# A change to a kernel

A Trainium2 kernel in Tile. Each change is traced through the code before it is run; then its result is given, and at the end why.

## The inputs

From the reference program:

~~~python
D_MODEL = 1024
BATCH = 1
SEQ = 2048
DEPTH = 2
D_MIX = D_MODEL
DN_HEADS = 4
DN_DK = 128
DN_DV = 128
DN_CONV = 4
DN_CHUNK = 64
DN_WIDTH = DN_HEADS * DN_DV
DN_KEY_WIDTH = DN_HEADS * DN_DK
GLA_HEADS = 4
GLA_DK = 64
GLA_DV = 128
GLA_GATE_RANK = 16
GLA_TAU = 16.0
GLA_CHUNK = 16
GLA_WIDTH = GLA_HEADS * GLA_DV
GLA_KEY_WIDTH = GLA_HEADS * GLA_DK
IN_SIZES = (DN_KEY_WIDTH, DN_KEY_WIDTH, DN_WIDTH,
            DN_WIDTH,
            DN_HEADS, DN_HEADS,
            GLA_KEY_WIDTH, GLA_KEY_WIDTH, GLA_WIDTH,
            GLA_WIDTH,
            GLA_GATE_RANK)
D_IN_PROJ = 3 * 512 + 512 + 4 + 4 + 256 + 256 + 512 + 512 + 16
DEEPNORM_ALPHA = (2.0 * DEPTH) ** 0.25
DEEPNORM_BETA = (8.0 * DEPTH) ** -0.25
NORM_EPS = 1e-6
kernel_name = "hymba_style_gdn_gla_deepnorm"
_drawn_inputs = setup_inputs
def setup_inputs(seed: int = 0) -> dict:
    key = jax.random.key(seed)
    ks = jax.random.split(key, 12)
    f32 = jnp.float32
    x = jax.random.normal(ks[0], (BATCH, SEQ, D_MODEL), f32)
    col_scale = jnp.concatenate([
        jnp.ones((2 * DN_KEY_WIDTH,), f32),
        jnp.full((DN_WIDTH,), DEEPNORM_BETA, f32),
        jnp.ones((DN_WIDTH + 2 * DN_HEADS + 2 * GLA_KEY_WIDTH,), f32),
        jnp.full((GLA_WIDTH,), DEEPNORM_BETA, f32),
        jnp.ones((GLA_WIDTH + GLA_GATE_RANK,), f32)])
    w_in = jax.random.normal(ks[1], (DEPTH, D_MODEL, D_IN_PROJ), f32) * (D_MODEL ** -0.5) * col_scale
    conv_w = jax.random.normal(ks[2], (DEPTH, DN_CONV, DN_KEY_WIDTH * 2 + DN_WIDTH), f32) * (DN_CONV ** -0.5)
    dn_a_log = jnp.log(jax.random.uniform(ks[3], (DEPTH, DN_HEADS), f32, 1.0, 16.0))
    dt = jnp.exp(jax.random.uniform(ks[4], (DEPTH, DN_HEADS), f32, math.log(1e-3), math.log(1e-1)))
    dn_dt_bias = dt + jnp.log(-jnp.expm1(-dt))
    gla_gate_w2 = jax.random.normal(ks[5], (DEPTH, GLA_GATE_RANK, GLA_KEY_WIDTH), f32) * (GLA_GATE_RANK ** -0.5)
    gla_gate_b = 0.1 * jax.random.normal(ks[6], (DEPTH, GLA_KEY_WIDTH), f32)
    dn_norm_g = 1.0 + 0.02 * jax.random.normal(ks[7], (DEPTH, DN_DV), f32)
    gla_norm_g = 1.0 + 0.02 * jax.random.normal(ks[8], (DEPTH, GLA_DV), f32)
    w_out = jax.random.normal(ks[9], (DEPTH, D_MIX, D_MODEL), f32) * (D_MIX ** -0.5) * DEEPNORM_BETA
    ln_g = 1.0 + 0.02 * jax.random.normal(ks[10], (DEPTH, D_MODEL), f32)
    ln_b = 0.02 * jax.random.normal(ks[11], (DEPTH, D_MODEL), f32)
    return {"x": x, "w_in": w_in, "conv_w": conv_w, "dn_a_log": dn_a_log,
            "dn_dt_bias": dn_dt_bias, "gla_gate_w2": gla_gate_w2, "gla_gate_b": gla_gate_b,
            "dn_norm_g": dn_norm_g, "gla_norm_g": gla_norm_g, "w_out": w_out,
            "ln_g": ln_g, "ln_b": ln_b}
def setup_inputs(seed=0):
    import zlib
    import numpy as np
    out = dict(_drawn_inputs(seed))
    spreads = {}
    factors = {'gla_gate_b': 5.837, 'dn_norm_g': 8.0, 'gla_norm_g': 8.0}
    for name, (base, spread) in spreads.items():
        noise = np.random.default_rng([zlib.crc32(name.encode()), seed]).standard_normal(out[name].shape)
        drawn = base * np.exp(spread * noise) if base else spread * noise
        out[name] = __import__('jax').numpy.asarray(drawn.astype(out[name].dtype))
    for name, factor in factors.items():
        out[name] = (out[name] * factor).astype(out[name].dtype)
    return out
~~~

## The kernel

This version passes the check below. Parts that the changes do not touch are left out, as marked.

~~~python
import math
from contextlib import ExitStack
from functools import partial
import concourse.bass as bass
import concourse.tile as tile
from concourse import mybir
from concourse._compat import with_exitstack
F32 = mybir.dt.float32
F32R = mybir.dt.float32r
U8 = mybir.dt.uint8
AF = mybir.ActivationFunctionType
ALU = mybir.AluOpType
AX = mybir.AxisListType
PSUM = bass.MemoryType.PSUM
DRAM = bass.MemoryType.DRAM
P = 128
D = 1024
KT = D // P
BLK = 512
NC = BLK // P
HALF = 1024
NB = HALF // BLK
NCH = HALF // P
EPS = 1e-6
TAU = 16.0
Q0, K0, V0, Z0, B0, GQ0, GK0, GV0, GZ0, GR0 = 0, 512, 1024, 1536, 2048, 2056, 2312, 2568, 3080, 3592
SLOTS = {"xt": 4, "wh": 3, "wl": 3, "wr": 2, "oT": 10, "kT": 3, "kd": 3, "dec": 2, "U": 2, "Nn": 2, "lf": 2, "g4": 4,
         "qT": 2, "vb": 2, "raw": 2, "y": 3, "o": 2, "cc": 4, "ncc": 2, "sk": 2, "rk": 4, "sqq": 2, "ssd": 2, "rsd": 2,
         "ssq": 2, "rs": 2, "edec": 2, "bst": 2, "bmv": 2, "rst": 2, "nb": 2, "U32": 2}
BANKS = {"pj": 2, "tr": 3, "ch": 2, "mg": 1}
LEVELS_BLOCK = (64, 32, 16)
LEVELS_MASK = (8, 4, 2, 1)
@with_exitstack
def hymba_trunk(ctx: ExitStack, tc, x, w_in, conv_w, dn_a_log, dn_dt_bias, gla_gate_w2, gla_gate_b,
# ... lines 35 to 40 left out
    cp = ctx.enter_context(tc.tile_pool(name="cp", bufs=1))
    sb = ctx.enter_context(tc.tile_pool(name="sb", bufs=2))
    ps = ctx.enter_context(tc.tile_pool(name="ps", bufs=2, space=PSUM))
    dr = ctx.enter_context(tc.tile_pool(name="dr", bufs=2, space=DRAM))
    uid = [0]
    def T(shape, tag, dt=F32):
        uid[0] += 1
        return sb.tile(shape, dt, tag=tag, name=f"{tag}_{uid[0]}", bufs=SLOTS.get(tag, 1))
    def PS(shape, tag):
        uid[0] += 1
        return ps.tile(shape, F32, tag=tag, name=f"{tag}_{uid[0]}", bufs=BANKS[tag])
    def C(shape, name, dt=F32):
        return cp.tile(shape, dt, tag=name, name=name)
    def small(w, tag):
        return T([P, w], tag)
    ident = C([P, P], "ident")
    tri = C([P, P], "tri")
    strict = C([P, P], "strict")
    ones = C([P, P], "ones")
# ... lines 60 to 66 left out
    mhalf = C([P, 8], "mhalf")
# ... lines 68 to 74 left out
    lmask = {}
# ... lines 76 to 89 left out
        lmask[s] = m
# ... lines 91 to 105 left out
    qpad = [C([P, NC, 2, 64], f"qpad{i}") for i in range(2)]
    for t in qpad:
        nc.gpsimd.memset(t, 0.0)
    cw = C([P, 48], "cw")
    cwh = C([P, 48], "cwh")
    gd = C([P, 1], "gd")
# ... lines 112 to 120 left out
    def bc(ap, n):
        return ap.unsqueeze(2).to_broadcast([ap.shape[0], ap.shape[1], n])
    def load_w(src, n_k, width_parts, k0=0):
        raw = T([P, n_k, sum(w for _, w in width_parts)], "wr")
        o = 0
        for c0, w in width_parts:
            nc.sync.dma_start(raw[:, :, o:o + w],
                              src[k0 * P:(k0 + n_k) * P, c0:c0 + w].rearrange("(k p) c -> p k c", p=P))
            o += w
        hi = T([P, n_k, o], "wh", F32R)
        nc.scalar.copy(hi, raw)
        lo = T([P, n_k, o], "wl", F32R)
        nc.vector.tensor_tensor(out=lo, in0=raw, in1=hi.bitcast(F32), op=ALU.subtract)
        return hi, lo
    def load_group(l, c0):
        return load_w(w_in[l], KT, [(c0, P)])
    later, anchor, tables = [], [], []
    def issue_after(ins, prev):
        tc.add_manual_dep(ins.ins, prev.ins.name,
                          mybir.DependencyInfo(mybir.DependencyClass.NoSync, mybir.DependencyReason.DATA),
                          reason="order")
    def run_later():
        while later:
            later.pop(0)()
    def proj_group(w, xtb):
        hi, lo = w
        xh, xl = xtb
        acc = PS([P, BLK], "pj")
        for k in range(KT):
            nc.tensor.matmul(acc, hi[:, k, :], xh[:, k, :], start=(k == 0), stop=False)
            nc.tensor.matmul(acc, hi[:, k, :], xl[:, k, :], start=False, stop=False)
        for k in range(KT):
            nc.tensor.matmul(acc, lo[:, k, :], xh[:, k, :], start=False, stop=(k == KT - 1))
        return acc
    def load_row(src, t):
        row = T([P, D], "g4")
        nc.sync.dma_start(row, src[t:t + P, :])
        return row
    def prep_xt(rows):
        hi = T([P, KT, BLK], "xt", F32R)
        lo = T([P, KT, BLK], "xt", F32R)
# ... lines 162 to 172 left out
    def layer_params(l):
        nc.gpsimd.memset(halo, 0.0)
        cwr = T([48, P], "Tb")
        nc.sync.dma_start(cwr, conv_w[l].rearrange("k (g p) -> (k g) p", p=P))
        pt = PS([P, 48], "tr")
        nc.tensor.transpose(pt, cwr, ident[:48, :48])
        nc.vector.tensor_copy(cw, pt)
        nc.vector.tensor_scalar(out=cwh, in0=cw, scalar1=0.5, scalar2=None, op0=ALU.mult)
        nc.sync.dma_start(gd, dn_norm_g[l].rearrange("(p o) -> p o", o=1))
        nc.sync.dma_start(gg, gla_norm_g[l].rearrange("(p o) -> p o", o=1))
        raw = T([50, 256], "Y")
        w2, bias = gla_gate_w2[l], gla_gate_b[l].rearrange("(o e) -> o e", o=1)
        for r, w in ((0, w2), (16, bias), (17, w2), (33, bias), (34, w2)):
# ... lines 186 to 194 left out
        nc.vector.tensor_scalar(out=nega, in0=nega, scalar1=-1.0, scalar2=None, op0=ALU.mult)
    def load_v(l, p, with_small, between=lambda: None):
        parts = [(GV0 + 256 * p, 256)]
        if with_small:
            parts += [(GR0, 16), (B0, 8)]
        ws = []
        for k0, n in (((0, 3), (3, 3), (6, 2)) if with_small else ((0, 4), (4, 4))):
            h, lo = load_w(w_in[l], n, parts, k0)
            between()
            ws += [(h[:, i, :], lo[:, i, :]) for i in range(n)]
        return ws
    def proj_v(ws, xtb, b, sm):
        wd = ws[0][0].shape[-1]
        v = T([P, NC, 256], "g4")
# ... lines 209 to 221 left out
    def dn_gates(sm):
        W = NCH * 4
# ... lines 224 to 234 left out
        nc.scalar.activation(e, e, AF.Exp, scale=-1.0)
# ... lines 236 to 250 left out
        row = T([W, P], "Tb")
        nc.vector.tensor_copy(row, pr)
        grow = dr.tile([NCH, 4, P], F32, tag="gr", name=f"gr_{uid[0]}", bufs=2)
        nc.sync.dma_start(grow.rearrange("c h t -> (c h) t"), row)
        return (beta, eg), (ngc, grow)
    def dn_decay(cums, n, decd):
        ngc, grow = cums
        h, b = divmod(n, NB)
        d = T([P, NC, P], "dec")
        nc.sync.dma_start(d, grow[b * NC:(b + 1) * NC, h, :].unsqueeze(0).to_broadcast([P, NC, P]))
        nc.gpsimd.affine_select(out=d, in_=d, pattern=[[0, NC], [1, P]], base=0, channel_multiplier=-1,
                                compare_op=ALU.is_ge, fill=-1e30)
        for c in range(NC):
            i = (b * NC + c) * 4 + h
            r = nc.scalar.activation(d[:, c, :], d[:, c, :], AF.Exp, bias=ngc[:, i:i + 1])
            if n == 0 and c == 0:
                issue_after(r, anchor[-1])
        nc.sync.dma_start(decd[n].rearrange("p (c t) -> p c t", c=NC), d)
    def gla_split(sm):
        hi, lo, gr = sm[:, :, 0:16], sm[:, :, 17:33], sm[:, :, 34:50]
        nc.scalar.copy(hi.bitcast(F32R), gr)
        nc.vector.tensor_tensor(out=lo, in0=gr, in1=hi, op=ALU.subtract)
        nc.vector.tensor_copy(gr, hi)
    def gla_gates(sm, p, b):
        pt = PS([50, NC, P], "tr")
# ... lines 276 to 282 left out
        nc.scalar.activation(a, pz, AF.Abs)
        issue_after(nc.scalar.activation(a, a, AF.Exp, scale=-1.0), tables[-1])
        nc.scalar.activation(a, a, AF.Ln, bias=1.0)
        nc.vector.scalar_tensor_tensor(out=a, in0=pz, scalar=0.0, in1=a, op0=ALU.min, op1=ALU.subtract)
        B = T([P, BLK], "lf")
        for c in range(NC):
            cs = slice(c * P, (c + 1) * P)
            nc.vector.tensor_tensor_scan(out=B[:, cs], data0=ones, data1=a[:, cs], initial=0.0,
                                         op0=ALU.mult, op1=ALU.add)
        return B
    def finish_head(o, gain):
        pt = PS([P, NC, P], "ch")
        for c in range(NC):
            tc.keep_in_program_order(nc.tensor.transpose(pt[:, c, :], o[:, c, :], ident))
        oT = T([P, BLK], "oT")
        nc.scalar.activation(oT, pt.rearrange("p c t -> p (c t)"), AF.Copy, scale=gain)
        return oT
    def gla_qk(pq, pk):
        qT = T([P, BLK], "qT")
        kT = T([P, BLK], "kT")
        nc.scalar.activation(qT, pq, AF.Copy, scale=0.125)
        nc.scalar.copy(kT, pk)
        return qT, kT
    def gla_block(p, qk, B, v, S):
        it = 1.0 / TAU
        qT, kT = qk
        B3 = B.rearrange("p (c t) -> p c t", c=NC)
        QE = T([P, BLK], "vb")
        EB = T([P, BLK], "y")
        anchor.append(nc.scalar.activation(EB, B, AF.Exp, scale=it))
        nc.vector.tensor_tensor(out=QE, in0=qT, in1=EB, op=ALU.mult)
        edec = small(NC, "edec")
        nc.vector.tensor_copy(edec, EB.rearrange("p (c t) -> p c t", c=NC)[:, :, P - 1])
        A = T([P, NC, 2, P], "g4")
        nc.gpsimd.memset(A, 0.0)
        banks = [PS([P, BLK], "tr") for _ in range(2)]
        d32 = [t[:, 0:256].rearrange("p (k c i) -> p k c i", k=2, c=NC) for t in banks]
        d64 = [t[0:64, 256:512].rearrange("p (c i) -> p c i", c=NC) for t in banks]
        for c in range(NC):
            for h in range(2):
                for j in range(0, P, 32):
                    r, cs = slice(64 * h, 64 * h + 64), slice(c * P + j, c * P + j + 32)
                    nc.tensor.matmul(d32[h][j:j + 32, 0, c, :], kT[r, cs], qT[r, cs], start=True, stop=True)
        def level(s):
            n = BLK // (2 * s)
            w = T([P, 515], "raw")[:, 0:BLK]
            w3 = w.rearrange("p (n t) -> p n t", n=n)
            Bn = B.rearrange("p (n t) -> p n t", n=n)
            nc.vector.tensor_tensor(out=w3, in0=Bn, in1=Bn[:, :, s - 1:s].to_broadcast([P, n, 2 * s]),
                                    op=ALU.subtract)
            nc.scalar.activation(w3[:, :, 0:s], w3[:, :, 0:s], AF.Exp, scale=-it)
            nc.scalar.activation(w3[:, :, s:], w3[:, :, s:], AF.Exp, scale=it)
            lv = T([P, BLK], "y")
            l3 = lv.rearrange("p (n t) -> p n t", n=n)
            nc.vector.tensor_tensor(out=l3[:, :, 0:s], in0=w3[:, :, 0:s],
                                    in1=kT.rearrange("p (n t) -> p n t", n=n)[:, :, 0:s], op=ALU.mult)
            nc.vector.tensor_tensor(out=l3[:, :, s:], in0=w3[:, :, s:],
                                    in1=qT.rearrange("p (n t) -> p n t", n=n)[:, :, s:], op=ALU.mult)
            return lv
        for s in LEVELS_BLOCK:
            lv = level(s)
            for c in range(NC):
                for h in range(2):
                    r = slice(64 * h, 64 * h + 64)
                    for j in range(0, P, 2 * s):
                        dst = (d64[h][:, c, :] if s == 64 else d32[h][j:j + s, 1, c, :] if s == 32
                               else d32[h][j:j + s, 0, c, s:])
                        nc.tensor.matmul(dst, lv[r, c * P + j:c * P + j + s], lv[r, c * P + j + s:c * P + j + 2 * s],
                                         start=True, stop=True)
        run_later()
        Ad = T([P, NC, 2, 32], "Y")
        for h in range(2):
            nc.scalar.copy(A[0:64, :, h, 64:128], d64[h])
            for j in (0, 64):
                nc.scalar.copy(A[j:j + 32, :, h, j + 32:j + 64], d32[h][j:j + 32, 1])
            nc.vector.tensor_tensor(out=Ad[:, :, h, :], in0=d32[h][:, 0], in1=m0.unsqueeze(1).to_broadcast([P, NC, 32]),
                                    op=ALU.mult)
        for s in LEVELS_MASK:
            n = BLK // (2 * s)
            q3 = qT.rearrange("p (n t) -> p n t", n=n)[:, :, s:]
            Bn = B.rearrange("p (n t) -> p n t", n=n)
            w = T([P, 515], "raw")[:, 0:BLK]
            if s > 1:
                w3 = w.rearrange("p (n t) -> p n t", n=n)
                nc.vector.tensor_tensor(out=w3, in0=Bn, in1=Bn[:, :, s - 1:s].to_broadcast([P, n, 2 * s]),
                                        op=ALU.subtract)
                nc.scalar.activation(w3[:, :, 0:s], w3[:, :, 0:s], AF.Exp, scale=-it)
                nc.scalar.activation(w3[:, :, s:], w3[:, :, s:], AF.Exp, scale=it)
                e3 = w3[:, :, s:]
                nc.vector.tensor_tensor(out=w3[:, :, 0:s], in0=w3[:, :, 0:s],
                                        in1=kT.rearrange("p (n t) -> p n t", n=n)[:, :, 0:s], op=ALU.mult)
                left = w
            else:
                e3 = w[:, 0:n].unsqueeze(2)
                nc.vector.tensor_tensor(out=e3, in0=Bn[:, :, 1:2], in1=Bn[:, :, 0:1], op=ALU.subtract)
                nc.scalar.activation(e3, e3, AF.Exp, scale=it)
                left = kT
            qp = qpad[s in (8, 2)]
            for h in range(2):
                r = slice(64 * h, 64 * h + 64)
                dst = qp[r, :, h, :].rearrange("p c (n s) -> p c n s", s=s)
                c4 = lambda t: t[r].rearrange("p (c n) s -> p c n s", c=NC)
                nc.vector.tensor_tensor(out=dst, in0=c4(e3), in1=c4(q3), op=ALU.mult)
            pl = PS([P, NC, 2, 16], "tr")
            for c in range(NC):
                for j in range(0, P, 32):
                    nc.tensor.matmul(pl[j:j + 32, c, :, :], left[:, c * P + j:c * P + j + 32],
                                     qp[:, c, :, j // 2:j // 2 + 16], start=True, stop=True)
            dst = Ad.rearrange("p c h (n t) -> p (c h) n t", t=2 * s)[:, :, :, s:]
            msk = lmask[s].rearrange("p (n s) -> p n s", s=s).unsqueeze(1).to_broadcast([P, 2 * NC, 16 // s, s])
            nc.vector.copy_predicated(dst, msk, pl.rearrange("p c h (n s) -> p (c h) n s", s=s))
        for j in range(0, P, 32):
            copy = nc.vector.tensor_copy if j % 64 else nc.scalar.copy
            copy(A[j:j + 32, :, :, j:j + 32], Ad[j:j + 32])
        KE = T([P, 515], "raw")[:, 0:BLK]
        nc.vector.tensor_tensor(out=KE.rearrange("p (c t) -> p c t", c=NC),
                                in0=B3[:, :, P - 1:P].to_broadcast([P, NC, P]), in1=B3, op=ALU.subtract)
        nc.scalar.activation(KE, KE, AF.Exp, scale=it)
        nc.vector.tensor_tensor(out=KE, in0=KE, in1=kT, op=ALU.mult)
        pt = PS([P, NC, P], "tr")
        for c in range(NC):
            nc.tensor.transpose(pt[:, c, :], KE[:, c * P:(c + 1) * P], ident)
        kend = T([P, NC, P], "kd")
        nc.scalar.copy(kend, pt)
        os_ = [T([P, NC, P], "o") for _ in range(2)]
        ssq = small(2 * NC, "ssq")
        for c in range(NC):
            cs = slice(c * P, (c + 1) * P)
            pn = PS([P, P], "mg")
            for h in range(2):
                r = slice(64 * h, 64 * h + 64)
                po = PS([P, P], "ch")
                nc.tensor.matmul(po, A[:, c, h, :], v[:, c, h * P:(h + 1) * P], start=True, stop=False)
                nc.tensor.matmul(po, QE[r, cs], S[r, :], start=False, stop=True)
                nc.scalar.activation(T([P, P], "sq", mybir.dt.bfloat16), po, AF.Square, scale=P ** -0.5, accum_out=ssq[:, 2 * c + h:2 * c + h + 1])
                nc.vector.tensor_copy(os_[h][:, c, :], po)
                nc.tensor.matmul(pn[r, :], kend[:, c, r], v[:, c, h * P:(h + 1) * P], start=True, stop=True)
            nc.vector.scalar_tensor_tensor(out=S, in0=S, scalar=edec[:, c:c + 1], in1=pn, op0=ALU.mult, op1=ALU.add)
            s2 = ssq[:, 2 * c:2 * c + 2]
            nc.vector.tensor_scalar(out=s2, in0=s2, scalar1=EPS, scalar2=None, op0=ALU.add)
            nc.gpsimd.tensor_tensor(out=s2, in0=s2, in1=mhalf[:, 0:2], op=ALU.pow)
            for h in range(2):
                nc.scalar.activation(os_[h][:, c, :], os_[h][:, c, :], AF.Copy, scale=ssq[:, 2 * c + h:2 * c + h + 1])
        return [(os_[h], gg) for h in range(2)]
    def conv_silu(acc, grp, dst_tag, by_tanh=False):
        raw = T([P, 515], "raw")
        nc.gpsimd.tensor_copy(raw[:, 0:3], halo[:, grp, :])
        nc.scalar.copy(raw[:, 3:515], acc)
        nc.gpsimd.tensor_copy(halo[:, grp, :], raw[:, 512:515])
        w = cwh if by_tanh else cw
        y = T([P, BLK], "y")
        nc.scalar.activation(y, acc, AF.Copy, scale=w[:, 36 + grp:37 + grp])
        for k in (2, 1, 0):
            nc.vector.scalar_tensor_tensor(out=y, in0=raw[:, k:k + BLK], scalar=w[:, 12 * k + grp:12 * k + grp + 1],
                                           in1=y, op0=ALU.mult, op1=ALU.add)
        dst = T([P, BLK], dst_tag)
        if by_tanh:
            nc.scalar.activation(dst, y, AF.Tanh)
            nc.vector.scalar_tensor_tensor(out=dst, in0=dst, scalar=1.0, in1=y, op0=ALU.add, op1=ALU.mult)
        else:
            nc.scalar.activation(dst, y, AF.Silu)
        return dst
    def transpose4(src):
        pt = PS([P, NC, P], "tr")
        for c in range(NC):
            nc.tensor.transpose(pt[:, c, :], src[:, c * P:(c + 1) * P], ident)
        return pt
    def sumsq4(pt, dst):
        for c in range(NC):
            nc.scalar.activation(T([P, P], "sq", mybir.dt.bfloat16), pt[:, c, :], AF.Square, accum_out=dst[:, c:c + 1])
    def diag4(Nb):
        return bass.AP(Nb.tensor, Nb.offset, [Nb.ap[0], (4 * 32 + 4, 8), (32, 4), (1, 4)])
    def dn_cols(gates, h, b):
        beta, eg = gates
        hs = lambda t: t.rearrange("p (c h) -> p c h", h=4)[:, b * NC:(b + 1) * NC, h]
        return hs(beta), eg.rearrange("p f (c h) -> p f c h", h=4)[:, :, b * NC:(b + 1) * NC, h]
    def dn_keys(l, h, b, wk, xtb, gates, decd):
        beta, eg = dn_cols(gates, h, b)
        dec = T([P, NC, P], "dec")
        nc.sync.dma_start(dec, decd[h * NB + b].rearrange("p (c t) -> p c t", c=NC))
        kT = conv_silu(proj_group(wk, xtb), 4 + h, "kT", h == 0 and b == 0)
        pt = transpose4(kT)
        sk = small(NC, "sk")
        sumsq4(pt, sk)
        nc.vector.tensor_scalar(out=sk, in0=sk, scalar1=EPS, scalar2=None, op0=ALU.add)
        kd = T([P, NC, P], "kd")
        nc.vector.tensor_tensor(out=kd, in0=pt, in1=bc(eg[:, 1], P), op=ALU.mult)
# ... lines 470 to 480 left out
        Nn = T([P, NC, P], "Nn")
# ... lines 482 to 491 left out
        nd = dr.tile([NC, P, 32], F32, tag="nd", name=f"nd_{l}_{h}_{b}_{uid[0]}", bufs=3)
# ... lines 493 to 495 left out
        V = T([P, 8, 4, 4], "V")
        nc.vector.tensor_copy(V, diag4(Nb))
        nc.gpsimd.memset(V.rearrange("p n j i -> p n (j i)")[:, :, 0:16:5], 1.0)
        t8 = T([P, 8, 2], "t8")
        def axpy(dst, a, m, w):
            nc.vector.tensor_tensor(out=t8[:, :, 0:w], in0=a, in1=m, op=ALU.mult)
            nc.vector.tensor_tensor(out=dst, in0=dst, in1=t8[:, :, 0:w], op=ALU.add)
# ... lines 503 to 507 left out
        for n in range(8):
            w, t4 = 4 * n, tinit[:, :, 4 * n:4 * n + 4]
            if n:
# ... lines 511 to 513 left out
                R = T([P, 4, 4], "R")
                nc.vector.tensor_reduce(R, tmp, axis=AX.X, op=ALU.add)
                nc.vector.tensor_tensor(out=R, in0=R, in1=t4, op=ALU.add)
            else:
                R = t4
# ... lines 519 to 523 left out
        ud = dr.tile([NC, 4, 8, 4, 32], F32, tag="ud", name=f"ud_{l}_{h}_{b}_{uid[0]}", bufs=3)
# ... lines 525 to 528 left out
    def dn_merge(keys):
        kT, kd, dec, cc, rk, Nn, U32 = keys
        U = T([P, NC, P], "U")
# ... lines 532 to 540 left out
        py = PS([P, NC, 32], "mg")
# ... lines 542 to 545 left out
        Y = T([P, NC, 64], "Y")[:, :, 0:32]
# ... lines 547 to 557 left out
        py = PS([P, NC, 64], "mg")
# ... lines 559 to 567 left out
    def dn_rest(h, b, wv, wq, xtb, gates, keys, S):
        kT, kd, dec, cc, rk = keys[0:5]
        _, eg = dn_cols(gates, h, b)
        pt = transpose4(conv_silu(proj_group(wv, xtb), 8 + h, "y"))
        vb = T([P, NC, P], "vb")
        nc.vector.tensor_tensor(out=vb, in0=pt, in1=bc(rk, P), op=ALU.mult)
        qT = conv_silu(proj_group(wq, xtb), h, "qT")
# ... lines 575 to 578 left out
        at = T([P, NC, P], "at")
# ... lines 580 to 584 left out
        U = dn_merge(keys)
        o = T([P, NC, P], "o")
        ssq = small(NC, "ssd")
        def scale_o(c):
            tc.keep_in_program_order(
                nc.scalar.activation(o[:, c, :], o[:, c, :], AF.Copy, scale=ssq[:, c:c + 1]))
        for c in range(NC):
# ... lines 592 to 616 left out
            s1 = ssq[:, c:c + 1]
            nc.vector.tensor_tensor(out=s1, in0=s1, in1=sq_[:, c:c + 1], op=ALU.add)
            nc.gpsimd.tensor_tensor(out=s1, in0=s1, in1=mhalf[:, 0:1], op=ALU.pow)
        scale_o(NC - 1)
        return o, gd
    def gate(w, xtb, get, by_tanh=False):
        acc = proj_group(w, xtb)
        oT = get()
        y = T([P, BLK], "y")
        if by_tanh:
            nc.scalar.activation(y, acc, AF.Tanh, scale=0.5)
            nc.vector.scalar_tensor_tensor(out=y, in0=y, scalar=1.0, in1=acc, op0=ALU.add, op1=ALU.mult)
            nc.vector.scalar_tensor_tensor(out=oT, in0=oT, scalar=0.5, in1=y, op0=ALU.mult, op1=ALU.mult)
        else:
            nc.scalar.activation(y, acc, AF.Silu)
            nc.vector.tensor_tensor(out=oT, in0=oT, in1=y, op=ALU.mult)
    def load_wo(l, n):
        hi = T([P, KT, BLK], "xt", F32R)
        lo = T([P, KT, BLK], "xt", F32R)
        for k in range(0, KT, 2):
            ks = slice(k, k + 2)
            raw = T([P, 2, BLK], "g4")
            nc.sync.dma_start(raw, w_out[l][k * P:(k + 2) * P, n * BLK:(n + 1) * BLK]
                              .rearrange("(k p) c -> p k c", p=P))
            nc.scalar.copy(hi[:, ks, :], raw)
            nc.vector.tensor_tensor(out=lo[:, ks, :], in0=raw, in1=hi[:, ks, :].bitcast(F32), op=ALU.subtract)
        return hi, lo
    def split_o(c, oTs, og):
        b, cs = c // NC, slice((c % NC) * P, (c % NC + 1) * P)
        oh = T([P, KT, P], "wh", F32R)
        ol = T([P, KT, P], "wl", F32R)
        gl = T([P, 4, P], "o")
        nc.sync.dma_start(gl, og[b][:, :, cs].rearrange("h p t -> p h t"))
        parts = [(slice(e, e + 1), oTs[e][b][:, cs].unsqueeze(1)) for e in range(4)] + [(slice(4, 8), gl)]
        for ks, src in parts:
            nc.scalar.copy(oh[:, ks, :], src)
            nc.vector.tensor_tensor(out=ol[:, ks, :], in0=src, in1=oh[:, ks, :].bitcast(F32), op=ALU.subtract)
        return oh, ol
    def out_half(o2, wo, n, y, st):
        (oh, ol), (wh, wl) = o2, wo
        acc = PS([P, BLK], "pj")
        for k in range(KT):
            nc.tensor.matmul(acc, oh[:, k, :], wh[:, k, :], start=(k == 0), stop=False)
            nc.tensor.matmul(acc, oh[:, k, :], wl[:, k, :], start=False, stop=False)
        for k in range(KT):
            nc.tensor.matmul(acc, ol[:, k, :], wh[:, k, :], start=False, stop=(k == KT - 1))
        nc.vector.scalar_tensor_tensor(out=y, in0=y, scalar=alpha, in1=acc, op0=ALU.mult, op1=ALU.add)
        nc.vector.bn_stats(st[:, n, :], y)
    def norm_rows(ys, st, lng, lnb, dst):
        mv = T([P, 2], "bmv")
        nc.vector.bn_aggr(mv, st)
        rst = small(1, "rst")
        nc.vector.tensor_scalar(out=rst, in0=mv[:, 1:2], scalar1=EPS, scalar2=None, op0=ALU.add)
        nc.gpsimd.tensor_tensor(out=rst, in0=rst, in1=mhalf[:, 0:1], op=ALU.pow)
        for n, y in enumerate(ys):
            nc.vector.scalar_tensor_tensor(out=y, in0=y, scalar=mv[:, 0:1], in1=lng[n], op0=ALU.subtract, op1=ALU.mult)
        for n, y in enumerate(ys):
            cs = slice(n * BLK, (n + 1) * BLK)
            nc.vector.scalar_tensor_tensor(out=y, in0=y, scalar=rst, in1=lnb[n], op0=ALU.mult, op1=ALU.add)
            nc.sync.dma_start(dst[:, cs], y)
    def out_proj(l, so, do, src, dst, oTs, og, wo, last):
        lng, lnb = [], []
        for dst_, src_, tag in ((lng, ln_g[l], "dec"), (lnb, ln_b[l], "Nn")):
# ... lines 680 to 697 left out
    cur = x[0]
    for l in range(depth):
        if l == depth - 1:
            nxt = out[0]
        else:
            nxt = [dr.tile([HALF, D], F32, tag=f"xs{i}", name=f"xs_{l}_{i}", bufs=1) for i in range(n_half)]
# ... lines 704 to 712 left out
        for hf in range(n_half):
            t0 = hf * HALF
            src, so = (cur, t0) if not isinstance(cur, list) else (cur[hf], 0)
            dst, do = (nxt, t0) if not isinstance(nxt, list) else (nxt[hf], 0)
            sm = T([P, NCH, 58], "sm")
            nc.gpsimd.memset(sm, 1.0)
            og = [dr.tile([4, P, BLK], F32, tag=f"og{b}", name=f"og_{l}_{hf}_{b}", bufs=2) for b in range(NB)]
            oTs = [[None] * NB for _ in range(4)]
            keys, wk = {}, {}
            def keys_of(n):
                h, b = divmod(n, NB)
                if h < 4:
                    if b == 0:
                        wk[h] = load_group(l, K0 + P * h)
                    keys[n] = dn_keys(l, h, b, wk[h], xt[b], gates, decd)
            xt, vt, lfs, qk, wqk, og_t = [], {}, {}, {}, {}, {}
            def gla_load(p, b):
                lfs[p, b] = gla_gates(sm, p, b)
                if b == 0:
                    wqk[p] = load_group(l, GQ0 + P * p), load_group(l, GK0 + P * p)
                qk[p, b] = gla_qk(*(proj_group(w, xt[b]) for w in wqk[p]))
            def gla(p, b):
                outs = gla_block(p, qk[p, b], lfs[p, b], vt[p, b], Sg[p])
                og_t[p, b] = [None, None]
                def finish(h):
                    og_t[p, b][h] = finish_head(*outs[h])
                later.extend([lambda: finish(0), lambda: finish(1)])
# ... lines 740 to 749 left out
            decd = dr.tile([4 * NB, P, BLK], F32, tag="decd", name=f"decd_{l}_{hf}", bufs=2)
# ... lines 751 to 763 left out
            gla_load(1, 1)
            for n in range(4, 4 * NB):
                dn_decay(cums, n, decd)
            keys_of(0)
            def gla_gate(e):
                w = load_group(l, GZ0 + P * e)
                for b in range(NB):
                    get = lambda: og_t[e // 2, b][e % 2]
                    gate(w, xt[b], get, e == 0)
                    nc.sync.dma_start(og[b][e], get())
            def dn_gate(hs, bs=range(NB)):
                for b in bs:
                    for h in hs:
                        if (h, "z") not in wk:
                            wk[h, "z"] = load_group(l, Z0 + P * h)
                        gate(wk[h, "z"], xt[b], lambda: oTs[h][b])
            gla_gate(0)
            gla(1, 1)
            gates_at = {0: (gla_gate, 1), 1: (gla_gate, 2), 2: (gla_gate, 3), 3: (dn_gate, [0]), 5: (dn_gate, [1])}
            def dn_finish(h, b, t):
                oTs[h][b] = finish_head(*t)
            for h in range(4):
                for b in range(NB):
# ... lines 787 to 801 left out
        cur = nxt
_INS = ["x", "w_in", "conv_w", "dn_a_log", "dn_dt_bias", "gla_gate_w2", "gla_gate_b", "dn_norm_g", "gla_norm_g",
        "w_out", "ln_g", "ln_b"]
def kernel(**inputs):
# ... lines 806 to 812 left out
    for name in _INS:
        a = _np.ascontiguousarray(inputs[name])
        arrays[f"in_{name}_dram"] = a
        args.append(nc.dram_tensor(f"in_{name}_dram", a.shape, _mybir.dt.from_np(a.dtype), kind="ExternalInput").ap())
    args.append(nc.dram_tensor("out_0_dram", inputs["x"].shape, F32, kind="ExternalOutput").ap())
# ... lines 818 to 822 left out
~~~

## The check

Each version is built for the chip and then run in the instruction-level simulator with its race detector on. The run must end, and the outputs must be finite and agree with the reference within bounds. A version can fail by a data race, a semaphore race, a deadlock, NaN or inf, wrong values, a read of memory that it has not written, or a refusal by the build. The simulator fills memory that was never written with NaN and refuses most reads of bytes that still belong to an earlier tile. Tile gives a tile its slot at its first write; tiles of one tag take their slots in the order in which the code first writes them, while other ready work may be reordered; a deadlock over slots is found when the kernel is built.

## Change 1, to the kernel above

~~~diff
--- before.py
+++ after.py
@@ -24,7 +24,7 @@
 EPS = 1e-6
 TAU = 16.0
 Q0, K0, V0, Z0, B0, GQ0, GK0, GV0, GZ0, GR0 = 0, 512, 1024, 1536, 2048, 2056, 2312, 2568, 3080, 3592
-SLOTS = {"xt": 4, "wh": 3, "wl": 3, "wr": 2, "oT": 10, "kT": 3, "kd": 3, "dec": 2, "U": 2, "Nn": 2, "lf": 2, "g4": 4,
+SLOTS = {"xt": 4, "wh": 3, "wl": 3, "wr": 2, "oT": 6, "kT": 3, "kd": 3, "dec": 2, "U": 2, "Nn": 2, "lf": 2, "g4": 4, "tt": 1, "lv": 2, "Sc": 3,
          "qT": 2, "vb": 2, "raw": 2, "y": 3, "o": 2, "cc": 4, "ncc": 2, "sk": 2, "rk": 4, "sqq": 2, "ssd": 2, "rsd": 2,
          "ssq": 2, "rs": 2, "edec": 2, "bst": 2, "bmv": 2, "rst": 2, "nb": 2, "U32": 2}
 BANKS = {"pj": 2, "tr": 3, "ch": 2, "mg": 1}
@@ -103,11 +103,10 @@
     for r in range(4):
         nc.vector.tensor_copy(tinit[:, r, :].rearrange("p (g r) -> p g r", r=4)[:, :, r], oh8)
     halo = C([P, 12, 3], "halo")
-    qpad = [C([P, NC, 2, 64], f"qpad{i}") for i in range(2)]
+    qpad = [C([P, 2, BLK], f"qpad{i}") for i in range(1)]
     for t in qpad:
         nc.gpsimd.memset(t, 0.0)
     cw = C([P, 48], "cw")
-    cwh = C([P, 48], "cwh")
     gd = C([P, 1], "gd")
     gg = C([P, 1], "gg")
     w2b = C([50, 256], "w2b", F32R)
@@ -134,7 +133,7 @@
         return hi, lo
     def load_group(l, c0):
         return load_w(w_in[l], KT, [(c0, P)])
-    later, anchor, tables = [], [], []
+    later, anchor, tables, silus = [], [], [], []
     def issue_after(ins, prev):
         tc.add_manual_dep(ins.ins, prev.ins.name,
                           mybir.DependencyInfo(mybir.DependencyClass.NoSync, mybir.DependencyReason.DATA),
@@ -177,7 +176,6 @@
         pt = PS([P, 48], "tr")
         nc.tensor.transpose(pt, cwr, ident[:48, :48])
         nc.vector.tensor_copy(cw, pt)
-        nc.vector.tensor_scalar(out=cwh, in0=cw, scalar1=0.5, scalar2=None, op0=ALU.mult)
         nc.sync.dma_start(gd, dn_norm_g[l].rearrange("(p o) -> p o", o=1))
         nc.sync.dma_start(gg, gla_norm_g[l].rearrange("(p o) -> p o", o=1))
         raw = T([50, 256], "Y")
@@ -263,8 +261,8 @@
         for c in range(NC):
             i = (b * NC + c) * 4 + h
             r = nc.scalar.activation(d[:, c, :], d[:, c, :], AF.Exp, bias=ngc[:, i:i + 1])
-            if n == 0 and c == 0:
-                issue_after(r, anchor[-1])
+            issue_after(r, anchor[-1])
+            anchor[-1] = r
         nc.sync.dma_start(decd[n].rearrange("p (c t) -> p c t", c=NC), d)
     def gla_split(sm):
         hi, lo, gr = sm[:, :, 0:16], sm[:, :, 17:33], sm[:, :, 34:50]
@@ -284,12 +282,19 @@
         issue_after(nc.scalar.activation(a, a, AF.Exp, scale=-1.0), tables[-1])
         nc.scalar.activation(a, a, AF.Ln, bias=1.0)
         nc.vector.scalar_tensor_tensor(out=a, in0=pz, scalar=0.0, in1=a, op0=ALU.min, op1=ALU.subtract)
-        B = T([P, BLK], "lf")
-        for c in range(NC):
-            cs = slice(c * P, (c + 1) * P)
-            nc.vector.tensor_tensor_scan(out=B[:, cs], data0=ones, data1=a[:, cs], initial=0.0,
-                                         op0=ALU.mult, op1=ALU.add)
-        return B
+        f = T([P, BLK], "lf")
+        anchor.append(nc.scalar.activation(f, a, AF.Exp, scale=1.0 / TAU))
+        return f
+    def span_decays(f):
+        t = T([P, BLK], "tt")
+        spans, o, prev = {1: f}, 0, f
+        for s in (2, 4, 8, 16, 32, 64, 128):
+            n = BLK // s
+            cur = t[:, o:o + n]
+            p2 = prev.rearrange("p (n t) -> p n t", t=2)
+            nc.gpsimd.tensor_tensor(out=cur, in0=p2[:, :, 0], in1=p2[:, :, 1], op=ALU.mult)
+            spans[s], o, prev = cur, o + n, cur
+        return spans
     def finish_head(o, gain):
         pt = PS([P, NC, P], "ch")
         for c in range(NC):
@@ -303,144 +308,126 @@
         nc.scalar.activation(qT, pq, AF.Copy, scale=0.125)
         nc.scalar.copy(kT, pk)
         return qT, kT
-    def gla_block(p, qk, B, v, S):
-        it = 1.0 / TAU
+    def gla_block(p, qk, f, v, S):
         qT, kT = qk
-        B3 = B.rearrange("p (c t) -> p c t", c=NC)
-        QE = T([P, BLK], "vb")
-        EB = T([P, BLK], "y")
-        anchor.append(nc.scalar.activation(EB, B, AF.Exp, scale=it))
-        nc.vector.tensor_tensor(out=QE, in0=qT, in1=EB, op=ALU.mult)
-        edec = small(NC, "edec")
-        nc.vector.tensor_copy(edec, EB.rearrange("p (c t) -> p c t", c=NC)[:, :, P - 1])
+        spans = span_decays(f)
+        edec = spans[P]
+        def double(k, q, s, kd, qd):
+            n = BLK // (2 * s)
+            sp = spans[s].rearrange("p (n t) -> p n t", t=2)
+            c = lambda t: t.rearrange("p (n t) -> p n t", n=n)
+            nc.vector.tensor_tensor(out=c(kd)[:, :, 0:s], in0=c(k)[:, :, 0:s],
+                                    in1=sp[:, :, 1:2].to_broadcast([P, n, s]), op=ALU.mult)
+            nc.scalar.copy(c(kd)[:, :, s:], c(k)[:, :, s:])
+            for r, d in qd:
+                nc.vector.tensor_tensor(out=c(d)[:, :, s:], in0=c(q)[r, :, s:],
+                                        in1=sp[r, :, 0:1].to_broadcast([r.stop - r.start, n, s]), op=ALU.mult)
+                nc.scalar.copy(c(d)[:, :, 0:s], c(q)[r, :, 0:s])
+        qs = T([P, BLK], "y")
+        nc.vector.tensor_tensor(out=qs, in0=qT, in1=f, op=ALU.mult)
+        lv = {1: (kT, qs)}
+        tags = {2: "y", 4: "Nn", 8: "U", 16: "raw", 32: "vb", 64: "lv"}
+        for s in (1, 2, 4, 8, 16, 32):
+            t = tags[2 * s]
+            kn, qn = (T([P, 515], t)[:, 0:BLK] for _ in range(2))  if t == "raw" else (T([P, BLK], t) for _ in range(2))
+            double(*lv[s], s, kn, [(slice(0, P), qn)])
+            lv[2 * s] = kn, qn
+        KE = T([P, BLK], "at")
+        QE = qpad[0]
+        double(*lv[64], 64, KE, [(slice(64 * h, 64 * h + 64), QE[64 * h:64 * h + 64, h, :]) for h in range(2)])
+        pt = PS([P, NC, P], "tr")
+        for c in range(NC):
+            first = nc.tensor.transpose(pt[:, c, :], KE[:, c * P:(c + 1) * P], ident)
+        kend = T([P, NC, P], "kd")
+        nc.scalar.copy(kend, pt)
         A = T([P, NC, 2, P], "g4")
         nc.gpsimd.memset(A, 0.0)
         banks = [PS([P, BLK], "tr") for _ in range(2)]
+        pl = [PS([P, 4, NC, 16], t) for t in ("tr", "mg")]
         d32 = [t[:, 0:256].rearrange("p (k c i) -> p k c i", k=2, c=NC) for t in banks]
         d64 = [t[0:64, 256:512].rearrange("p (c i) -> p c i", c=NC) for t in banks]
-        for c in range(NC):
-            for h in range(2):
-                for j in range(0, P, 32):
-                    r, cs = slice(64 * h, 64 * h + 64), slice(c * P + j, c * P + j + 32)
-                    nc.tensor.matmul(d32[h][j:j + 32, 0, c, :], kT[r, cs], qT[r, cs], start=True, stop=True)
-        def level(s):
-            n = BLK // (2 * s)
-            w = T([P, 515], "raw")[:, 0:BLK]
-            w3 = w.rearrange("p (n t) -> p n t", n=n)
-            Bn = B.rearrange("p (n t) -> p n t", n=n)
-            nc.vector.tensor_tensor(out=w3, in0=Bn, in1=Bn[:, :, s - 1:s].to_broadcast([P, n, 2 * s]),
-                                    op=ALU.subtract)
-            nc.scalar.activation(w3[:, :, 0:s], w3[:, :, 0:s], AF.Exp, scale=-it)
-            nc.scalar.activation(w3[:, :, s:], w3[:, :, s:], AF.Exp, scale=it)
-            lv = T([P, BLK], "y")
-            l3 = lv.rearrange("p (n t) -> p n t", n=n)
-            nc.vector.tensor_tensor(out=l3[:, :, 0:s], in0=w3[:, :, 0:s],
-                                    in1=kT.rearrange("p (n t) -> p n t", n=n)[:, :, 0:s], op=ALU.mult)
-            nc.vector.tensor_tensor(out=l3[:, :, s:], in0=w3[:, :, s:],
-                                    in1=qT.rearrange("p (n t) -> p n t", n=n)[:, :, s:], op=ALU.mult)
-            return lv
+        rows = [slice(64 * h, 64 * h + 64) for h in range(2)]
+        pn = PS([P, NC, P], "ch")
+        chain = [None]
+        def small_mm(*a):
+            m = nc.tensor.matmul(*a, start=True, stop=True)
+            if chain[0] is not None:
+                issue_after(m, chain[0])
+            chain[0] = m
+        for c in range(NC):
+            for h, r in enumerate(rows):
+                small_mm(pn[r, c, :], kend[:, c, r], v[:, c, h * P:(h + 1) * P])
         for s in LEVELS_BLOCK:
-            lv = level(s)
+            kl, ql = lv[s]
             for c in range(NC):
-                for h in range(2):
-                    r = slice(64 * h, 64 * h + 64)
-                    for j in range(0, P, 2 * s):
+                for j in range(0, P, 2 * s):
+                    for h, r in enumerate(rows):
+                        o = c * P + j
                         dst = (d64[h][:, c, :] if s == 64 else d32[h][j:j + s, 1, c, :] if s == 32
                                else d32[h][j:j + s, 0, c, s:])
-                        nc.tensor.matmul(dst, lv[r, c * P + j:c * P + j + s], lv[r, c * P + j + s:c * P + j + 2 * s],
-                                         start=True, stop=True)
+                        if s == 16:
+                            small_mm(d32[h][j:j + 32, 0, c, :], kT[r, o:o + 32], qT[r, o:o + 32])
+                        small_mm(dst, kl[r, o:o + s], ql[r, o + s:o + 2 * s])
+        for m, s in enumerate(LEVELS_MASK):
+            kl, ql = lv[s]
+            for c in range(NC):
+                for j in range(0, P, 32):
+                    for h, r in enumerate(rows):
+                        o = c * P + j
+                        qh = ql[r, o:o + 32].rearrange("p (n t) -> p n t", t=2 * s)[:, :, s:]
+                        small_mm(pl[h][j:j + 32, m, c, :].rearrange("p (n t) -> p n t", t=s), kl[r, o:o + 32], qh)
         run_later()
+        Sall = [S] + [T([P, P], "Sc") for _ in range(NC - 1)]
         Ad = T([P, NC, 2, 32], "Y")
+        for c in range(NC - 1):
+            nc.vector.scalar_tensor_tensor(out=Sall[c + 1], in0=Sall[c], scalar=edec[:, c:c + 1], in1=pn[:, c, :],
+                                           op0=ALU.mult, op1=ALU.add)
         for h in range(2):
             nc.scalar.copy(A[0:64, :, h, 64:128], d64[h])
             for j in (0, 64):
                 nc.scalar.copy(A[j:j + 32, :, h, j + 32:j + 64], d32[h][j:j + 32, 1])
             nc.vector.tensor_tensor(out=Ad[:, :, h, :], in0=d32[h][:, 0], in1=m0.unsqueeze(1).to_broadcast([P, NC, 32]),
                                     op=ALU.mult)
-        for s in LEVELS_MASK:
-            n = BLK // (2 * s)
-            q3 = qT.rearrange("p (n t) -> p n t", n=n)[:, :, s:]
-            Bn = B.rearrange("p (n t) -> p n t", n=n)
-            w = T([P, 515], "raw")[:, 0:BLK]
-            if s > 1:
-                w3 = w.rearrange("p (n t) -> p n t", n=n)
-                nc.vector.tensor_tensor(out=w3, in0=Bn, in1=Bn[:, :, s - 1:s].to_broadcast([P, n, 2 * s]),
-                                        op=ALU.subtract)
-                nc.scalar.activation(w3[:, :, 0:s], w3[:, :, 0:s], AF.Exp, scale=-it)
-                nc.scalar.activation(w3[:, :, s:], w3[:, :, s:], AF.Exp, scale=it)
-                e3 = w3[:, :, s:]
-                nc.vector.tensor_tensor(out=w3[:, :, 0:s], in0=w3[:, :, 0:s],
-                                        in1=kT.rearrange("p (n t) -> p n t", n=n)[:, :, 0:s], op=ALU.mult)
-                left = w
-            else:
-                e3 = w[:, 0:n].unsqueeze(2)
-                nc.vector.tensor_tensor(out=e3, in0=Bn[:, :, 1:2], in1=Bn[:, :, 0:1], op=ALU.subtract)
-                nc.scalar.activation(e3, e3, AF.Exp, scale=it)
-                left = kT
-            qp = qpad[s in (8, 2)]
+        for m, s in enumerate(LEVELS_MASK):
+            msk = lmask[s].rearrange("p (n s) -> p n s", s=s).unsqueeze(1).to_broadcast([P, NC, 16 // s, s])
             for h in range(2):
-                r = slice(64 * h, 64 * h + 64)
-                dst = qp[r, :, h, :].rearrange("p c (n s) -> p c n s", s=s)
-                c4 = lambda t: t[r].rearrange("p (c n) s -> p c n s", c=NC)
-                nc.vector.tensor_tensor(out=dst, in0=c4(e3), in1=c4(q3), op=ALU.mult)
-            pl = PS([P, NC, 2, 16], "tr")
-            for c in range(NC):
-                for j in range(0, P, 32):
-                    nc.tensor.matmul(pl[j:j + 32, c, :, :], left[:, c * P + j:c * P + j + 32],
-                                     qp[:, c, :, j // 2:j // 2 + 16], start=True, stop=True)
-            dst = Ad.rearrange("p c h (n t) -> p (c h) n t", t=2 * s)[:, :, :, s:]
-            msk = lmask[s].rearrange("p (n s) -> p n s", s=s).unsqueeze(1).to_broadcast([P, 2 * NC, 16 // s, s])
-            nc.vector.copy_predicated(dst, msk, pl.rearrange("p c h (n s) -> p (c h) n s", s=s))
+                dst = Ad[:, :, h, :].rearrange("p c (n t) -> p c n t", t=2 * s)[:, :, :, s:]
+                nc.vector.copy_predicated(dst, msk, pl[h][:, m].rearrange("p c (n s) -> p c n s", s=s))
         for j in range(0, P, 32):
             copy = nc.vector.tensor_copy if j % 64 else nc.scalar.copy
             copy(A[j:j + 32, :, :, j:j + 32], Ad[j:j + 32])
-        KE = T([P, 515], "raw")[:, 0:BLK]
-        nc.vector.tensor_tensor(out=KE.rearrange("p (c t) -> p c t", c=NC),
-                                in0=B3[:, :, P - 1:P].to_broadcast([P, NC, P]), in1=B3, op=ALU.subtract)
-        nc.scalar.activation(KE, KE, AF.Exp, scale=it)
-        nc.vector.tensor_tensor(out=KE, in0=KE, in1=kT, op=ALU.mult)
-        pt = PS([P, NC, P], "tr")
-        for c in range(NC):
-            nc.tensor.transpose(pt[:, c, :], KE[:, c * P:(c + 1) * P], ident)
-        kend = T([P, NC, P], "kd")
-        nc.scalar.copy(kend, pt)
+        ssq = small(2 * NC, "ssq")
+        po = [PS([P, 2, 2, P], "ch") for _ in range(2)]
+        for c in range(NC):
+            for h in range(2):
+                d = po[c // 2][:, c % 2, h, :]
+                nc.tensor.matmul(d, A[:, c, h, :], v[:, c, h * P:(h + 1) * P], start=True, stop=False)
+                nc.tensor.matmul(d, QE[:, h, c * P:(c + 1) * P], Sall[c], start=False, stop=True)
+                nc.scalar.activation(T([P, P], "sq", mybir.dt.bfloat16), d, AF.Square, scale=P ** -0.5,
+                                     accum_out=ssq[:, 2 * c + h:2 * c + h + 1])
+        nc.vector.scalar_tensor_tensor(out=S, in0=Sall[NC - 1], scalar=edec[:, NC - 1:NC], in1=pn[:, NC - 1, :],
+                                       op0=ALU.mult, op1=ALU.add)
+        nc.vector.tensor_scalar(out=ssq, in0=ssq, scalar1=EPS, scalar2=None, op0=ALU.add)
+        nc.gpsimd.tensor_tensor(out=ssq, in0=ssq, in1=mhalf, op=ALU.pow)
         os_ = [T([P, NC, P], "o") for _ in range(2)]
-        ssq = small(2 * NC, "ssq")
-        for c in range(NC):
-            cs = slice(c * P, (c + 1) * P)
-            pn = PS([P, P], "mg")
+        for c in range(NC):
             for h in range(2):
-                r = slice(64 * h, 64 * h + 64)
-                po = PS([P, P], "ch")
-                nc.tensor.matmul(po, A[:, c, h, :], v[:, c, h * P:(h + 1) * P], start=True, stop=False)
-                nc.tensor.matmul(po, QE[r, cs], S[r, :], start=False, stop=True)
-                nc.scalar.activation(T([P, P], "sq", mybir.dt.bfloat16), po, AF.Square, scale=P ** -0.5, accum_out=ssq[:, 2 * c + h:2 * c + h + 1])
-                nc.vector.tensor_copy(os_[h][:, c, :], po)
-                nc.tensor.matmul(pn[r, :], kend[:, c, r], v[:, c, h * P:(h + 1) * P], start=True, stop=True)
-            nc.vector.scalar_tensor_tensor(out=S, in0=S, scalar=edec[:, c:c + 1], in1=pn, op0=ALU.mult, op1=ALU.add)
-            s2 = ssq[:, 2 * c:2 * c + 2]
-            nc.vector.tensor_scalar(out=s2, in0=s2, scalar1=EPS, scalar2=None, op0=ALU.add)
-            nc.gpsimd.tensor_tensor(out=s2, in0=s2, in1=mhalf[:, 0:2], op=ALU.pow)
-            for h in range(2):
-                nc.scalar.activation(os_[h][:, c, :], os_[h][:, c, :], AF.Copy, scale=ssq[:, 2 * c + h:2 * c + h + 1])
+                nc.scalar.activation(os_[h][:, c, :], po[c // 2][:, c % 2, h, :], AF.Copy,
+                                     scale=ssq[:, 2 * c + h:2 * c + h + 1])
         return [(os_[h], gg) for h in range(2)]
-    def conv_silu(acc, grp, dst_tag, by_tanh=False):
+    def conv_silu(acc, grp, dst_tag):
         raw = T([P, 515], "raw")
         nc.gpsimd.tensor_copy(raw[:, 0:3], halo[:, grp, :])
         nc.scalar.copy(raw[:, 3:515], acc)
         nc.gpsimd.tensor_copy(halo[:, grp, :], raw[:, 512:515])
-        w = cwh if by_tanh else cw
+        w = cw
         y = T([P, BLK], "y")
         nc.scalar.activation(y, acc, AF.Copy, scale=w[:, 36 + grp:37 + grp])
         for k in (2, 1, 0):
             nc.vector.scalar_tensor_tensor(out=y, in0=raw[:, k:k + BLK], scalar=w[:, 12 * k + grp:12 * k + grp + 1],
                                            in1=y, op0=ALU.mult, op1=ALU.add)
         dst = T([P, BLK], dst_tag)
-        if by_tanh:
-            nc.scalar.activation(dst, y, AF.Tanh)
-            nc.vector.scalar_tensor_tensor(out=dst, in0=dst, scalar=1.0, in1=y, op0=ALU.add, op1=ALU.mult)
-        else:
-            nc.scalar.activation(dst, y, AF.Silu)
+        issue_after(nc.scalar.activation(dst, y, AF.Silu), silus[-1])
         return dst
     def transpose4(src):
         pt = PS([P, NC, P], "tr")
@@ -460,7 +447,7 @@
         beta, eg = dn_cols(gates, h, b)
         dec = T([P, NC, P], "dec")
         nc.sync.dma_start(dec, decd[h * NB + b].rearrange("p (c t) -> p c t", c=NC))
-        kT = conv_silu(proj_group(wk, xtb), 4 + h, "kT", h == 0 and b == 0)
+        kT = conv_silu(proj_group(wk, xtb), 4 + h, "kT")
         pt = transpose4(kT)
         sk = small(NC, "sk")
         sumsq4(pt, sk)
@@ -619,17 +606,12 @@
             nc.gpsimd.tensor_tensor(out=s1, in0=s1, in1=mhalf[:, 0:1], op=ALU.pow)
         scale_o(NC - 1)
         return o, gd
-    def gate(w, xtb, get, by_tanh=False):
+    def gate(w, xtb, get):
         acc = proj_group(w, xtb)
         oT = get()
         y = T([P, BLK], "y")
-        if by_tanh:
-            nc.scalar.activation(y, acc, AF.Tanh, scale=0.5)
-            nc.vector.scalar_tensor_tensor(out=y, in0=y, scalar=1.0, in1=acc, op0=ALU.add, op1=ALU.mult)
-            nc.vector.scalar_tensor_tensor(out=oT, in0=oT, scalar=0.5, in1=y, op0=ALU.mult, op1=ALU.mult)
-        else:
-            nc.scalar.activation(y, acc, AF.Silu)
-            nc.vector.tensor_tensor(out=oT, in0=oT, in1=y, op=ALU.mult)
+        issue_after(nc.scalar.activation(y, acc, AF.Silu), silus[-1])
+        nc.vector.tensor_tensor(out=oT, in0=oT, in1=y, op=ALU.mult)
     def load_wo(l, n):
         hi = T([P, KT, BLK], "xt", F32R)
         lo = T([P, KT, BLK], "xt", F32R)
@@ -645,9 +627,10 @@
         b, cs = c // NC, slice((c % NC) * P, (c % NC + 1) * P)
         oh = T([P, KT, P], "wh", F32R)
         ol = T([P, KT, P], "wl", F32R)
-        gl = T([P, 4, P], "o")
+        gl = T([P, 6, P], "g4")
         nc.sync.dma_start(gl, og[b][:, :, cs].rearrange("h p t -> p h t"))
-        parts = [(slice(e, e + 1), oTs[e][b][:, cs].unsqueeze(1)) for e in range(4)] + [(slice(4, 8), gl)]
+        parts = [(slice(0, 2), gl[:, 0:2]), (slice(4, 8), gl[:, 2:6])]
+        parts += [(slice(e, e + 1), oTs[e][b][:, cs].unsqueeze(1)) for e in (2, 3)]
         for ks, src in parts:
             nc.scalar.copy(oh[:, ks, :], src)
             nc.vector.tensor_tensor(out=ol[:, ks, :], in0=src, in1=oh[:, ks, :].bitcast(F32), op=ALU.subtract)
@@ -716,7 +699,7 @@
             dst, do = (nxt, t0) if not isinstance(nxt, list) else (nxt[hf], 0)
             sm = T([P, NCH, 58], "sm")
             nc.gpsimd.memset(sm, 1.0)
-            og = [dr.tile([4, P, BLK], F32, tag=f"og{b}", name=f"og_{l}_{hf}_{b}", bufs=2) for b in range(NB)]
+            og = [dr.tile([6, P, BLK], F32, tag=f"og{b}", name=f"og_{l}_{hf}_{b}", bufs=2) for b in range(NB)]
             oTs = [[None] * NB for _ in range(4)]
             keys, wk = {}, {}
             def keys_of(n):
@@ -764,22 +747,27 @@
             gla_load(1, 1)
             for n in range(4, 4 * NB):
                 dn_decay(cums, n, decd)
-            keys_of(0)
+            silus.append(nc.scalar.preload_act_table_set("silu_and_others"))
+            issue_after(silus[-1], anchor[-1])
             def gla_gate(e):
                 w = load_group(l, GZ0 + P * e)
                 for b in range(NB):
                     get = lambda: og_t[e // 2, b][e % 2]
-                    gate(w, xt[b], get, e == 0)
-                    nc.sync.dma_start(og[b][e], get())
+                    gate(w, xt[b], get)
+                    nc.sync.dma_start(og[b][2 + e], get())
             def dn_gate(hs, bs=range(NB)):
                 for b in bs:
                     for h in hs:
                         if (h, "z") not in wk:
                             wk[h, "z"] = load_group(l, Z0 + P * h)
                         gate(wk[h, "z"], xt[b], lambda: oTs[h][b])
+                        if h < 2:
+                            nc.sync.dma_start(og[b][h], oTs[h][b])
             gla_gate(0)
+            gla_gate(1)
             gla(1, 1)
-            gates_at = {0: (gla_gate, 1), 1: (gla_gate, 2), 2: (gla_gate, 3), 3: (dn_gate, [0]), 5: (dn_gate, [1])}
+            keys_of(0)
+            gates_at = {1: (gla_gate, 2), 2: (gla_gate, 3), 3: (dn_gate, [0]), 5: (dn_gate, [1])}
             def dn_finish(h, b, t):
                 oTs[h][b] = finish_head(*t)
             for h in range(4):
~~~

### Trace

1. Hunks in order.
- `SLOTS`: "oT" goes from 10 to 6; new tags "tt" 1, "lv" 2, "Sc" 3.
- `qpad` becomes one `[P, 2, BLK]` constant; `cwh` and its write are removed.
- New list `silus`; `dn_decay` chains every Exp behind `anchor[-1]`.
- `gla_gates` returns `f = exp(a/TAU)` instead of the scan; `span_decays` fills a "tt" tile on GpSimd.
- `gla_block` is rewritten: levels in tags "y", "Nn", "U", "raw", "vb", "lv", "at"; PSUM `pt`, `banks`, `pl[0]` in "tr", `pl[1]` in "mg", `pn` and two `po` in "ch"; `Sall` in "Sc".
- `conv_silu` and `gate` lose the tanh path and follow `silus[-1]`.
- `split_o` uses `gl` `[P, 6, P]` in "g4"; `og` has 6 rows.
- Main loop: table preload, `gla_gate(1)` moved up, `keys_of(0)` moved down, DN heads 0 and 1 stored to `og`.

2. `span_decays`. Widths are 256, 128, 64, 32, 16, 8, 4 at offsets 0, 256, 384, 448, 480, 496, 504, ending at 508 of 512. `edec = spans[P]` has 4 columns, one per chunk. All operands are in SBUF, which GpSimd may use.

3. `double`. At s=1, n=256: even keys are multiplied by f at the odd position, and odd queries (`qs = qT*f`) by f at the even position. So `lv[s]` holds k decayed to the end of its span and q decayed from its start, inclusive. A first-half key times a second-half query gives exp((B_j − B_i)/τ). At s=64, `KE` and `QE` match the old definitions. The other head's rows of `QE` keep the memset zeros, so the 128-row contraction with `Sall[c]` picks one head.

4. SBUF slots. "y" holds `qs`, `kn`, `qn`, which is 3 of 3, until the mask matmuls. Does the `y` tile of `gate` need a slot earlier? `gla_gate(0)` and `gla_gate(1)` write theirs before `gla(1, 1)` and release them after the multiply. "Nn", "U", "raw", "vb" and "lv" take 2 of 2, and "at" takes 1 of 1. `keys_of(0)` now follows `gla(1, 1)`, so its "Nn" tile no longer stands in front. "Sc" takes 3 of 3. Lines 740 to 749, 751 to 763 and 787 to 801 are left out, so the "oT" peak against 6 cannot be counted.

5. "tr", 3 banks. `pt` is written first and freed by `nc.scalar.copy(kend, pt)`. Then `banks[0]`, `banks[1]` and `pl[0]` take all 3. `pl` is 4·4·16·4 = 1024 bytes, inside one bank. The `kend` copy needs none of these tiles, so this count closes.

6. "ch", `BANKS["ch"] = 2`. In code order within one `gla_block`, the first writes are:
- `pn`, `[P, 4, 128]`, 2048 bytes, by `small_mm(pn[r, c, :], ...)`;
- the `pt` tiles of `finish_head`, if `run_later()` holds any;
- `po[0]`, 2048 bytes, at c=0;
- `po[1]` at c=2.

The last reader of each tile fixes its release:
- `pn`: `scalar_tensor_tensor(out=S, in0=Sall[NC - 1], ..., in1=pn[:, NC - 1, :])`.
- `po[0]`: the copies into `os_`, with `scale=ssq[:, ...]`.

7. Run by hand. `pn` takes slot A. The `finish_head` tiles pass through slot B in turn, each freed by its `oT` activation. `po[0]` takes slot B at c=0, and c=1 writes the same tile. At c=2, `po[1]` needs a slot, so either A or B must be freed without `po[1]`.

8. Can slot B be freed? The `os_` copies of `po[0]` read `ssq` after `tensor_scalar(out=ssq, in0=ssq, ...)` and the `pow` with `mhalf`, both over all 8 columns. Those wait for the Square activations of c=2 and c=3, which read `po[1]`. Slot B therefore depends on `po[1]`.

9. Can slot A be freed? The last `pn` reader writes `S`. It reads `Sall[3]`, `edec[:, 3:4]` and `pn[:, 3, :]`, all written before any `po`. As a writer of `S` it waits for the earlier readers of `S = Sall[0]`. These are the update into `Sall[1]` and the c=0 matmuls `matmul(d, QE[:, h, 0:128], Sall[0])`, which need only `po[0]`. It stands after the `po` loop in the code, but it is a VectorE instruction and that loop contains no VectorE work. So it runs after c=0, `pn` is released and `po[1]` takes slot A. The cycle suspected in step 7 does not form.

10. What do `po[0]` and `po[1]` hold back afterwards? They need `ssq` and two "o" slots for `os_`. The previous block's `os_` tiles are freed by its `finish_head` transposes, issued at this block's `run_later()` ahead of `po[0]`. Those need an "oT" slot each. Four blocks give 8 GLA `oT` tiles per half. `gla_gate(0)` reads `og_t[0, b][0]`, so (0,0) and (0,1) were finished by then, which is 4 tiles. The moved `gla_gate(1)` gates and stores the other two, so all four are released before `gla(1, 1)`. Tiles of (1,0) and (1,1) make 4, freed by `gla_gate` 2 and 3. DN heads 2 and 3 keep 4 tiles until `split_o`, and heads 0 and 1 leave through `og`. The printed lines are consistent with 6, but the timing of `dn_finish` is unseen.

11. PSUM flags. Each `po` slice is opened with `start=True` and closed by the next matmul. The Trainium skill, "PSUM — Partial Sum Buffer", says a first matmul clears the written-bits of the whole bank on its quadrants, so interleaved groups would break. The pairs on one bank are separated by the Square read, because Tile serializes TensorE and ScalarE on one bank. All other matmuls in `gla_block` are single-shot and overwrite, including the s=16 product over columns 16 to 31 of the diagonal block, which follows it through `chain`.

12. Row tiles. The same page warns that different row tiles must not write one bank together. Rows 0–63 (h=0) write `banks[0]` and `pl[0]`; rows 64–127 write `banks[1]` and `pl[1]`. `pn` and `po` now contract over all 128 rows.

13. Written before read. `d32[h][:, 0]` is fully written at j = 0, 32, 64, 96. `d32[h][j:j+32, 1]` is written and read at j = 0 and 64 only. `pl[h][:, m]` is covered for all four quadrants. `og[b]` rows 2 to 5 come from `gla_gate(0..3)` and rows 0, 1 from `dn_gate`; the call for `gates_at` and for heads 2, 3 lies in the left-out lines. `split_o` maps `gl[:, 0:2]` to k 0–1, `oTs[2]`, `oTs[3]` to k 2–3 and `gl[:, 2:6]` to k 4–7, the old order.

14. Operands. In the final `double`, `in0` and `in1` share rows `r`, and the output starts on the same partition. `copy_predicated` has one PSUM input. `mhalf` and `ssq` are both 8 wide. `silus[-1]` is appended before `gla_gate(0)` and `keys_of(0)`, the first printed callers.

15. ScalarE order. The preload follows `anchor[-1]`, the last decay Exp, which follows the `f` of `gla_load(1, 1)`. That `f` needs an "lf" slot of 2, released by block (0,1) or earlier, whose instructions do not wait on a Silu. No loop closes through these edges.

16. Space. "oT" frees 8 KiB. Additions are "tt" 2 KiB, "lv" 4 KiB, "Sc" 1.5 KiB and `qpad` unchanged at 4 KiB, net −0.5 KiB. `gl` at 3 KiB fits the 4 KiB "g4" slot.

17. Weighing. No fault follows from the printed lines. The riskiest new access is the first write of `po[1]` into a full "ch" tag, closed by the `out=S` update releasing `pn` after c=0. Next come the "oT" count of 6 and the fully used SBUF tags, which depend on left-out lines and would show as a deadlock at build. The forecast is a pass.

Verdict before the run: it passes the check (chance of passing: 60 in 100).

### Result

The version passed the check. It also gave the right result on a Trainium2 chip.

## Why change 1 passed

A near version failed with a data race:

~~~text
PsumBankConflict: PSUM bank conflict (core 0): PE WRITE(tr_105_735) and the earlier PE WRITE(tr_105_735) both use PSUM bank 0, partitions 0-31, and nothing orders them: the earlier instruction is PE instruction #446 and engine PE is only synchronized with PE instructions through #344. PSUM collision: two Tensor Engine matmuls from different row tiles (stationary operands at SBUF partitions 0 and 64, tiling mode 64x32) write the same PSUM bank quadrant (partitions 0-31 and 0-31) without ordering. The PE array runs different row tiles of one tiling mode concurrently; on trn2 this is NRT error 1004 (PSUM_COLLISION) at 4 or more fp32 columns per matmul and silently wrong sums at 1-2 columns.
[cut]
~~~

From that version to this one (the hunks that bear on the fault; one other is left out):

~~~diff
--- before.py
+++ after.py
@@ -344,9 +344,9 @@
         nc.gpsimd.memset(A, 0.0)
         banks = [PS([P, BLK], "tr") for _ in range(2)]
-        pl = PS([P, 4, NC, 2, 16], "tr")
+        pl = [PS([P, 4, NC, 16], t) for t in ("tr", "mg")]
         d32 = [t[:, 0:256].rearrange("p (k c i) -> p k c i", k=2, c=NC) for t in banks]
         d64 = [t[0:64, 256:512].rearrange("p (c i) -> p c i", c=NC) for t in banks]
         rows = [slice(64 * h, 64 * h + 64) for h in range(2)]
-        pn = PS([P, NC, P], "mg")
+        pn = PS([P, NC, P], "ch")
         chain = [None]
         def small_mm(*a):
@@ -376,5 +376,5 @@
                         o = c * P + j
                         qh = ql[r, o:o + 32].rearrange("p (n t) -> p n t", t=2 * s)[:, :, s:]
-                        small_mm(pl[j:j + 32, m, c, h, :].rearrange("p (n t) -> p n t", t=s), kl[r, o:o + 32], qh)
+                        small_mm(pl[h][j:j + 32, m, c, :].rearrange("p (n t) -> p n t", t=s), kl[r, o:o + 32], qh)
         run_later()
         Sall = [S] + [T([P, P], "Sc") for _ in range(NC - 1)]
~~~

The weak spot was the `LEVELS_MASK` matmuls. Their stationary operand `kl[r, o:o + 32]` spans 64 rows starting at partition 0 or 64, so heads 0 and 1 are different row tiles, issued back to back. The Trainium skill, "PSUM — Partial Sum Buffer", gives the rule: different row tiles may not write one bank and quadrant together. The message states the same rule.

The near version held both heads in `pl = PS([P, 4, NC, 2, 16], "tr")`, 2048 bytes, one bank, and both wrote partitions `j:j + 32`. The message names a "tr" tile, operands at partitions 0 and 64, mode 64x32 and partitions 0-31. That is `pl` at j=0: `d32[h]` already had a bank per head, and `pl` is the only "tr" tile that the printed hunks of the repair change. `chain` in `small_mm` did not help, because `issue_after` is a NoSync edge that fixes issue order only. With 16 columns per matmul, both sources predict error 1004 on the chip (not run).

`pl = [PS([P, 4, NC, 16], t) for t in ("tr", "mg")]` gives each head its own bank. The original kernel's shared `pl` was safe because it contracted all 128 rows against the zero-padded `qpad`.

Using "mg" moved `pn` to "ch", where `pn` and two `po` tiles share 2 banks. Of the work on `po`, the `out=S` update needs only the c=0 matmuls into `po[0]`, so it frees `pn` for `po[1]`.

The trace in hindsight. No step that bears on the verdict is false. Step 16's net of −0.5 KiB leaves out the removed `cwh`, 192 bytes per partition, which only adds room. Step 12 decided the hazard that the near version hit, by pairing each row range with its own `banks[h]` and `pl[h]`. Step 17 ranked the "ch" slot count as riskiest and left that hazard out. Step 9 closed the "ch" cycle correctly. The build, which finds slot deadlocks, settles that doubt, the "oT" count of 6 and the fully used SBUF tags. Steps 4, 10, 13 and 15 rested partly on left-out lines: the order of the `gla` and `gla_load` calls, the timing of `dn_finish`, and the `gates_at` calls.

To carry over. When a change replaces a 128-row contraction by 64-row matmuls whose stationary operands start at partitions 0 and 64, check that each row range writes its own PSUM tile, since a NoSync ordering edge does not separate them. Then recount the slots of any tag that took a displaced tile.
